# Moving the HGRN sample-state decay and the final rotary add of the queries from the Vector engine to GpSimd

A Trainium2 kernel in raw Bass, reviewed for correctness before it was run.

## The reference

~~~python
import jax, jax.numpy as jnp
from jax import lax
import numpy as np
D_MODEL = 1024
BATCH = 1
SEQ = 512
DEPTH = 2
DEC_BATCH = 8
DEC_SEQ = 16
PAST_LEN = 1024
CHUNK = 64
N_META = 16
Q_BLOCK = 128
EPS = 1e-6
MLA_HEADS = 8
QK_NOPE = 64
QK_ROPE = 32
V_HEAD = 64
Q_LORA = 256
KV_LORA = 128
ROPE_THETA = 10000.0
HG_HEADS = 4
HG_DK = 128
HG_DV = 128
D_FF = 2816
CONV_W = 3
MLA_WIDTH = MLA_HEADS * V_HEAD
HG_KW = HG_HEADS * HG_DK
HG_WIDTH = HG_HEADS * HG_DV
MIX_WIDTH = MLA_WIDTH + HG_WIDTH
IN_WIDTH = Q_LORA + KV_LORA + QK_ROPE + 2 * HG_KW + 2 * HG_WIDTH
kernel_name = 'hymba_mla_hgrn2_convglu_stream_step'
def rmsnorm(x, w):
    xf = x.astype(jnp.float32)
    y = xf * lax.rsqrt(jnp.mean(xf * xf, axis=-1, keepdims=True) + EPS)
    return (y * w.astype(jnp.float32)).astype(x.dtype)
def rope(x, pos):
    half = QK_ROPE // 2
    inv = ROPE_THETA ** (-jnp.arange(half, dtype=jnp.float32) / half)
    ang = pos.astype(jnp.float32)[:, None] * inv
    ang = ang.reshape((ang.shape[0],) + (1,) * (x.ndim - 3) + (half,))
    cos, sin = jnp.cos(ang), jnp.sin(ang)
    xf = x.astype(jnp.float32)
    x1, x2 = xf[..., :half], xf[..., half:]
    return jnp.concatenate([x1 * cos - x2 * sin, x1 * sin + x2 * cos], axis=-1).astype(x.dtype)
def split_in(z):
    sizes = (Q_LORA, KV_LORA, QK_ROPE, HG_KW, HG_KW, HG_WIDTH, HG_WIDTH)
    outs, off = [], 0
    for s in sizes:
        outs.append(z[..., off:off + s])
        off += s
    return outs
def mla_core(q_lat, q_pe, kv_lat, k_pe, q_pos, k_pos):
    scale = (QK_NOPE + QK_ROPE) ** -0.5
    s = (jnp.einsum('bthr,bsr->bhts', q_lat, kv_lat)
         + jnp.einsum('bthp,bsp->bhts', q_pe, k_pe)).astype(jnp.float32) * scale
    allowed = (q_pos // CHUNK)[:, None] >= (k_pos // CHUNK)[None, :]
    s = jnp.where(allowed[None, None], s, -jnp.inf)
    p = jax.nn.softmax(s, axis=-1).astype(kv_lat.dtype)
    return jnp.einsum('bhts,bsr->bthr', p, kv_lat)
def mla_prompt(q_lat, q_pe, kv_lat, k_pe, pos):
    L = q_lat.shape[1]
    outs = []
    for start in range(0, L, Q_BLOCK):
        stop = min(start + Q_BLOCK, L)
        last_chunk = (stop - 1 - N_META) // CHUNK
        kmax = min(L, N_META + (last_chunk + 1) * CHUNK)
        outs.append(mla_core(q_lat[:, start:stop], q_pe[:, start:stop], kv_lat[:, :kmax],
                             k_pe[:, :kmax], pos[start:stop], pos[:kmax]))
    return jnp.concatenate(outs, axis=1)
def hgrn_chunk(S, q, gl, k, v):
    C = q.shape[1]
    G = jnp.cumsum(gl, axis=1)
    G_last = G[:, -1]
    o_inter = jnp.einsum('bthk,bhkv->bthv', q * jnp.exp(G), S)
    tri = jnp.tril(jnp.ones((C, C), dtype=bool))
    diff = G[:, :, None] - G[:, None, :]
    decay = jnp.exp(jnp.where(tri[None, :, :, None, None], diff, -jnp.inf))
    A = jnp.einsum('bthk,btshk,bshk->bhts', q, decay, k)
    o = o_inter + jnp.einsum('bhts,bshv->bthv', A, v)
    S_new = jnp.exp(G_last)[..., None] * S + jnp.einsum('bshk,bshv->bhkv', k * jnp.exp(G_last[:, None] - G), v)
    return S_new, o
def hgrn2(hq, hf, hi, hg, lb, gain, S0, is_prompt):
    B, T, _ = hq.shape
    f32 = jnp.float32
    q = jax.nn.silu(hq.astype(f32)).reshape(B, T, HG_HEADS, HG_DK)
    zf = hf.astype(f32).reshape(B, T, HG_HEADS, HG_DK)
    lbh = lb.reshape(HG_HEADS, HG_DK)
    f = lbh + (1.0 - lbh) * jax.nn.sigmoid(zf)
    gl = jnp.log(f)
    k = (1.0 - lbh) * jax.nn.sigmoid(-zf)
    v = hi.astype(f32).reshape(B, T, HG_HEADS, HG_DV)
    S0 = S0.astype(f32)
    if is_prompt:
        n_pad = (-T) % CHUNK
        n_chunks = (T + n_pad) // CHUNK
        def to_chunks(a):
            a = jnp.pad(a, ((0, 0), (n_pad, 0), (0, 0), (0, 0)))
            return a.reshape(B, n_chunks, CHUNK, HG_HEADS, a.shape[-1]).swapaxes(0, 1)
        def step(S, xs):
            return hgrn_chunk(S, *xs)
        S_new, o = lax.scan(step, S0, (to_chunks(q), to_chunks(gl), to_chunks(k), to_chunks(v)))
        o = o.swapaxes(0, 1).reshape(B, n_chunks * CHUNK, HG_HEADS, HG_DV)[:, n_pad:]
    else:
        S_new, o = hgrn_chunk(S0, q, gl, k, v)
    o = rmsnorm(o, gain) * jax.nn.silu(hg.astype(f32).reshape(B, T, HG_HEADS, HG_DV))
    return o.reshape(B, T, HG_WIDTH).astype(hq.dtype), S_new
def token_mixers(h, pos, p, lb, kv_past, pe_past, past_pos, S0, is_prompt):
    B, T, _ = h.shape
    c_q, c_kv, k_pe, hq, hf, hi, hg = split_in(h @ p['w_in'])
    q = (rmsnorm(c_q, p['q_norm']) @ p['w_uq']).reshape(B, T, MLA_HEADS, QK_NOPE + QK_ROPE)
    q_nope = q[..., :QK_NOPE]
    q_pe = rope(q[..., QK_NOPE:], pos)
    kv_lat = rmsnorm(c_kv, p['kv_norm'])
    k_pe = rope(k_pe, pos)
    q_lat = jnp.einsum('bthd,rhd->bthr', q_nope, p['w_uk'])
    if is_prompt:
        o_lat = mla_prompt(q_lat, q_pe, kv_lat, k_pe, pos)
    else:
        o_lat = mla_core(q_lat, q_pe,
                         jnp.concatenate([kv_past.astype(kv_lat.dtype), kv_lat], axis=1),
                         jnp.concatenate([pe_past.astype(k_pe.dtype), k_pe], axis=1),
                         pos, jnp.concatenate([past_pos, pos]))
    o_a = jnp.einsum('bthr,rhd->bthd', o_lat, p['w_uv']).reshape(B, T, MLA_WIDTH)
    o_b, S_new = hgrn2(hq, hf, hi, hg, lb, p['hg_out_norm'], S0, is_prompt)
    y = jnp.concatenate([o_a, o_b], axis=-1) @ p['w_out']
    return y, kv_lat, k_pe, S_new
def conv_ffn(h, p, buf):
    u = h @ p['w_ffn_up']
    a, v = u[..., :D_FF], u[..., D_FF:]
    T = a.shape[1]
    ext = jnp.concatenate([buf.astype(a.dtype), a], axis=1)
    w = p['ffn_conv_w']
    c = p['ffn_conv_b'] + sum(ext[:, j:j + T] * w[j] for j in range(CONV_W))
    out = (jax.nn.silu(c) * v) @ p['w_ffn_down']
    return out, ext[:, -(CONV_W - 1):]
def layer(x, pos, p, lb, kv_past, pe_past, past_pos, S0, conv_buf, is_prompt):
    h = rmsnorm(x, p['norm_mix_pre'])
    mix, kv_lat, k_pe, S_new = token_mixers(h, pos, p, lb, kv_past, pe_past, past_pos, S0, is_prompt)
    x = x + rmsnorm(mix, p['norm_mix_post'])
    h = rmsnorm(x, p['norm_ffn_pre'])
    f, buf = conv_ffn(h, p, conv_buf)
    x = x + rmsnorm(f, p['norm_ffn_post'])
    return x, kv_lat, k_pe, S_new, buf
def setup_inputs(seed: int = 0) -> dict:
    key = jax.random.key(seed)
    ks = jax.random.split(key, 26)
    f32 = jnp.float32
    def nrm(k, shape, scale=1.0):
        return jax.random.normal(k, shape, f32) * scale
    def gain(k, shape):
        return 1.0 + 0.05 * jax.random.normal(k, shape, f32)
    return {
        'x_prompt': nrm(ks[0], (BATCH, SEQ, D_MODEL)),
        'x_sample': nrm(ks[1], (DEC_BATCH, DEC_SEQ, D_MODEL)),
        'cache_kv_latent': nrm(ks[2], (DEPTH, DEC_BATCH, PAST_LEN, KV_LORA)),
        'cache_k_rope': nrm(ks[3], (DEPTH, DEC_BATCH, PAST_LEN, QK_ROPE)),
        'state_hgrn': nrm(ks[4], (DEPTH, DEC_BATCH, HG_HEADS, HG_DK, HG_DV), 0.5),
        'state_ffn_conv': nrm(ks[5], (DEPTH, DEC_BATCH, CONV_W - 1, D_FF)),
        'meta_tokens': nrm(ks[6], (N_META, D_MODEL)),
        'w_in': nrm(ks[7], (DEPTH, D_MODEL, IN_WIDTH), D_MODEL ** -0.5),
        'norm_mix_pre': gain(ks[8], (DEPTH, D_MODEL)),
        'norm_mix_post': gain(ks[9], (DEPTH, D_MODEL)),
        'q_norm': gain(ks[10], (DEPTH, Q_LORA)),
        'kv_norm': gain(ks[11], (DEPTH, KV_LORA)),
        'w_uq': nrm(ks[12], (DEPTH, Q_LORA, MLA_HEADS * (QK_NOPE + QK_ROPE)), Q_LORA ** -0.5),
        'w_uk': nrm(ks[13], (DEPTH, KV_LORA, MLA_HEADS, QK_NOPE), KV_LORA ** -0.5),
        'w_uv': nrm(ks[14], (DEPTH, KV_LORA, MLA_HEADS, V_HEAD), KV_LORA ** -0.5),
        'hg_lower_bounds': 1.0 + 0.1 * jax.random.normal(ks[15], (DEPTH, HG_KW), f32),
        'hg_out_norm': gain(ks[16], (DEPTH, HG_DV)),
        'w_out': nrm(ks[17], (DEPTH, MIX_WIDTH, D_MODEL), MIX_WIDTH ** -0.5),
        'norm_ffn_pre': gain(ks[18], (DEPTH, D_MODEL)),
        'norm_ffn_post': gain(ks[19], (DEPTH, D_MODEL)),
        'w_ffn_up': nrm(ks[20], (DEPTH, D_MODEL, 2 * D_FF), D_MODEL ** -0.5),
        'ffn_conv_w': nrm(ks[21], (DEPTH, CONV_W, D_FF), CONV_W ** -0.5),
        'ffn_conv_b': nrm(ks[22], (DEPTH, D_FF), 0.01),
        'w_ffn_down': nrm(ks[23], (DEPTH, D_FF, D_MODEL), D_FF ** -0.5),
        'final_norm': gain(ks[24], (D_MODEL,)),
    }
def reference(x_prompt, x_sample, cache_kv_latent, cache_k_rope, state_hgrn, state_ffn_conv,
              meta_tokens, w_in, norm_mix_pre, norm_mix_post, q_norm, kv_norm, w_uq, w_uk, w_uv,
              hg_lower_bounds, hg_out_norm, w_out, norm_ffn_pre, norm_ffn_post, w_ffn_up,
              ffn_conv_w, ffn_conv_b, w_ffn_down, final_norm):
    lb_sm = jax.nn.softmax(hg_lower_bounds.astype(jnp.float32), axis=0)
    lb_all = jnp.cumsum(lb_sm, axis=0) - lb_sm[0]
    B = x_prompt.shape[0]
    Bs, Ts = x_sample.shape[0], x_sample.shape[1]
    meta = jnp.broadcast_to(meta_tokens.astype(x_prompt.dtype)[None], (B, N_META, D_MODEL))
    xp = jnp.concatenate([meta, x_prompt], axis=1)
    pos_p = jnp.arange(xp.shape[1], dtype=jnp.int32) - N_META
    past_pos = jnp.arange(cache_kv_latent.shape[2], dtype=jnp.int32)
    pos_s = cache_kv_latent.shape[2] + jnp.arange(Ts, dtype=jnp.int32)
    xs = x_sample
    p_kv, p_pe, p_S, p_buf = [], [], [], []
    s_kv, s_pe, s_S, s_buf = [], [], [], []
    for l in range(DEPTH):
        p = {'w_in': w_in[l], 'norm_mix_pre': norm_mix_pre[l], 'norm_mix_post': norm_mix_post[l],
             'q_norm': q_norm[l], 'kv_norm': kv_norm[l], 'w_uq': w_uq[l], 'w_uk': w_uk[l],
             'w_uv': w_uv[l], 'hg_out_norm': hg_out_norm[l], 'w_out': w_out[l],
             'norm_ffn_pre': norm_ffn_pre[l], 'norm_ffn_post': norm_ffn_post[l],
             'w_ffn_up': w_ffn_up[l], 'ffn_conv_w': ffn_conv_w[l], 'ffn_conv_b': ffn_conv_b[l],
             'w_ffn_down': w_ffn_down[l]}
        S0_p = jnp.zeros((B, HG_HEADS, HG_DK, HG_DV), jnp.float32)
        buf0_p = jnp.zeros((B, CONV_W - 1, D_FF), xp.dtype)
        xp, kv, pe, S, buf = layer(xp, pos_p, p, lb_all[l], None, None, None, S0_p, buf0_p, True)
        p_kv.append(kv); p_pe.append(pe); p_S.append(S); p_buf.append(buf)
        xs, kv, pe, S, buf = layer(xs, pos_s, p, lb_all[l], cache_kv_latent[l], cache_k_rope[l],
                                   past_pos, state_hgrn[l], state_ffn_conv[l], False)
        s_kv.append(kv); s_pe.append(pe); s_S.append(S); s_buf.append(buf)
    y_prompt = rmsnorm(xp[:, N_META:], final_norm)
    y_sample = rmsnorm(xs, final_norm)
    return (y_prompt, y_sample,
            jnp.stack(p_kv), jnp.stack(p_pe), jnp.stack(p_S), jnp.stack(p_buf),
            jnp.stack(s_kv), jnp.stack(s_pe), jnp.stack(s_S), jnp.stack(s_buf))
_drawn_inputs = setup_inputs
def setup_inputs(seed=0):
    import zlib
    import numpy as np
    out = dict(_drawn_inputs(seed))
    spreads = {}
    factors = {'q_norm': 4.356, 'ffn_conv_b': 6.862}
    for name, (base, spread) in spreads.items():
        noise = np.random.default_rng([zlib.crc32(name.encode()), seed]).standard_normal(out[name].shape)
        drawn = base * np.exp(spread * noise) if base else spread * noise
        out[name] = __import__('jax').numpy.asarray(drawn.astype(out[name].dtype))
    for name, factor in factors.items():
        out[name] = (out[name] * factor).astype(out[name].dtype)
    return out
~~~

## The kernel before

This version passed the check below.

Parts that the change does not touch are left out, as marked.

~~~python
from contextlib import ExitStack
import numpy as np
import concourse.bass as bass
from concourse import mybir
F32 = mybir.dt.float32
F32R = mybir.dt.float32r
U8 = mybir.dt.uint8
BF16 = mybir.dt.bfloat16
ALU = mybir.AluOpType
ACT = mybir.ActivationFunctionType
AX_X = mybir.AxisListType.X
P = 128
D = 1024
KD = D // P
DEPTH = 2
META = 16
SEQ = 512
DB, DT = 8, 16
SAMP = DB * DT
PT = META + SEQ
T = PT + SAMP
HALF = T // 2
PAST = 1024
PC = PAST // P
CH = 64
HM, NOPE, ROPE, VH = 8, 64, 32, 64
QL, KL = 256, 128
HG = 4
FF = 2816
KF = FF // P
FH = KF // 2
EPS = 1e-6
SCALE = float(NOPE + ROPE) ** -0.5
BIG = float(2.0 ** 100)
EXT = PT + 2 + DB * (DT + 2)
LEVELS = [64, 32, 16, 8, 4, 2, 1, 0]
W_PIECE = 1024
N_IN, N_UQ, N_OUT, N_UP, N_DOWN = 20, 2, KD, 2 * FH, FH
PIECES = N_IN + N_UQ + N_OUT + 2 * (N_UP + N_DOWN)
P_UQ = N_IN
P_OUT = P_UQ + N_UQ
P_UP = [P_OUT + N_OUT, P_OUT + N_OUT + N_UP + N_DOWN]
P_DOWN = [p + N_UP for p in P_UP]
RAW, SPL = 2, 3
T_HG = 4
T_UQ = T_HG + 4 * HG
T_UK = T_UQ + HM
T_OUT = T_UK + HM // 2
T_UP = [T_OUT + KD, T_OUT + KD + 2 * FH + KD]
T_DOWN = [t + 2 * FH for t in T_UP]
TILES = T_DOWN[1] + KD
C_MIXPRE, C_MIXPOST, C_FFNPRE, C_FFNPOST = 0, 8, 16, 24
C_QN, C_KVN, C_HGN, C_LB0, C_LB1, C_FIN, C_CB, C_CW = 32, 34, 35, 36, 40, 44, 52, 74
NCOL = C_CW + 3 * KF
def build(nc, a):
    ctx = ExitStack()
    sems = {}
    def sb(stack, name, shape, dt=F32):
        return stack.enter_context(nc.sbuf_tensor(name, shape, dt))
    with ctx:
        def S(name):
            if name not in sems:
                sems[name] = ctx.enter_context(nc.semaphore(name))
            return sems[name]
        X = sb(ctx, "X", [P, KD, T])
        Y = sb(ctx, "Y", [P, KD, T])
# ... lines 67 to 74 left out
        reset = sb(ctx, "reset", [P, T], BF16)
        rope = sb(ctx, "rope", [P, T])
        cols = sb(ctx, "cols", [P, DEPTH, NCOL])
        ind = sb(ctx, "ind", [P, DB])
# ... lines 79 to 85 left out
        R = sb(ctx, "R", [P, T])
        R2 = sb(ctx, "R2", [P, T])
        tmp = sb(ctx, "tmp", [P, 2, T])
        mix = ExitStack()
        kvn = sb(mix, "kvn", [P, T])
        kpe = sb(mix, "kpe", [P, T])
        ob = sb(mix, "ob", [P, HG, T])
        wA = sb(mix, "wA", [P, 1024])
        hg = ExitStack()
        cqh = sb(hg, "cqh", [P, 2, T], F32R)
        cql = sb(hg, "cql", [P, 2, T], F32R)
        gate = sb(hg, "gate", [P, 2, T])
        DE = sb(hg, "DE", [P, 2, T])
        Z = sb(hg, "Z", [P, 2, T])
        Am = sb(hg, "Am", [P, 6 * P])
        vtok = sb(hg, "vtok", [P, 6 * P])
        ktok = sb(hg, "ktok", [P, 6 * P])
        st = sb(hg, "st", [P, 5, P])
        S0 = sb(hg, "S0", [P, 2, DB * P])
        hg.close()
        att = ExitStack()
        ckT = sb(att, "ckT", [P, 2, PAST])
        cpe = sb(att, "cpe", [P, 2, PAST])
        pr = ExitStack()
        KT = sb(pr, "KT", [P, HM, PT])
        vt = sb(pr, "vt", [P, 5, HM * VH])
        Pp_ = sb(pr, "Pp", [P, 3, PT])
        Pt = sq
        mx = sb(pr, "mx", [P, 4, 4])
        mxm = sb(pr, "mxm", [META, 3, HM])
        pr.close()
        sa = ExitStack()
# ... lines 118 to 120 left out
        OL = sb(sa, "OL", [P, HM, SAMP])
        ms = sb(sa, "ms", [P, 2, 8])
        ql = tmp[:, :, :].rearrange("p a n -> p (a n)")[:, 0:DB * HM * DT]
        ntok = cpe[0:DT, 1, :]
        def qpe(b):
# ... lines 126 to 137 left out
        def pb(name):
            return ctx.enter_context(nc.psum_tensor(name, [P, 1024], F32))
        G = [pb("G0"), pb("G1")]
        WA, WB = pb("WA"), pb("WB")
        def halves(ps, n=HALF, p0=0, p1=P):
            return ps[p0:p1, :].rearrange("p (a n) -> p a n", a=2)[:, :, 0:n]
        def two(ap, n=HALF):
            return ap.rearrange("p (a n) -> p a n", n=n)
        def samples(ap, w=DT):
            return ap.rearrange("p (b t) -> p b t", t=w)
        NORM_SQ = [KD, 2, 1, 1, 1, 1, 1, KD, KD, KD]
        N_NORM = len(NORM_SQ)
        N_MIXPRE, N_CQ, N_CKV, N_HG, N_MIXPOST, N_FFNPRE, N_FFNPOST = 0, 1, 2, 3, 7, 8, 9
# ... lines 151 to 164 left out
        LV = len(LEVELS)
        SPLITS = 2 * KD + 2
        def slot_use(tt):
            return tt // 2 + 1
        def piece_end(g):
# ... lines 170 to 184 left out
        UNITS = [(0, -1)] + [(h, j) for h in range(HM) for j in range(4)]
        NU = len(UNITS)
# ... lines 187 to 201 left out
        N_CONST = 6
# ... lines 203 to 210 left out
        def _(sp):
# ... lines 212 to 215 left out
            for g in range(DEPTH * PIECES):
                if g % PIECES == P_OUT + 5:
                    l = g // PIECES
                    latents(l, 2)
# ... lines 220 to 224 left out
                if g >= RAW:
                    sp.wait_ge(S("w_split"), g - RAW + 1)
                sp.dma_start(wraw[:, g % RAW, :], a["wstream"][g // PIECES, g % PIECES])\
                    .then_inc(S(f"w_in{g % RAW}"), 16)
# ... lines 229 to 231 left out
                if g == 1:
                    for t_, name in ((ones, "ones"), (ident, "ident"), (mask_f, "masks"), (reset_f, "reset"),
                                     (rope, "rope"), (ind, "ind")):
                        sp.dma_start(t_[:, :] if len(t_.shape) == 2 else t_[:, :, :], a[name]).then_inc(S("const"), 16)
        @block.gpsimd
        def _(pool):
            pool.memset(zero[:, :], 0.0).then_inc(S("zero"), 1)
            pool.wait_ge(S("zero"), 1)
            zb = zero[:, 0:1].broadcast_to([P, W_PIECE])
            def residual(r):
                for k in range(KD):
                    pool.wait_ge(S("dx"), r * KD + k + 1)
                    pool.tensor_tensor(X[:, k, :], X[:, k, :], tmp[:, k % 2, :], ALU.add).then_inc(S("x"), 1)
            def split_out(l, heads):
                pool.wait_ge(S("tile"), l * TILES + T_UQ)
                for h in heads:
                    n = l * HG + h
                    pool.wait_ge(S("ob"), n + 1)
                    pool.tensor_tensor(Hh[:, 4 + h, :], ob[:, h, :], zero[:, 0:1].broadcast_to([P, T]), ALU.add)\
                        .then_inc(S("ob_hi"), 1)
                    pool.wait_ge(S("ob_hi"), n + 1)
                    pool.tensor_tensor(Hl[:, 4 + h, :], ob[:, h, :], Hh[:, 4 + h, :], ALU.subtract).then_inc(S("ob_split"), 1)
            def normalize(l):
                for u in range(1, NU):
                    n = unit_keys(UNITS[u][1])
                    pool.wait_ge(S("inv_sum"), l * (NU - 1) + u)
                    pp = Pp(u)[:, 0:n]
                    pool.tensor_tensor(pp, pp, mx[:, u % 4, 2:3].broadcast_to([P, n]), ALU.mult).then_inc(S("probs"), 1)
            for g in range(DEPTH * PIECES):
                l, i = divmod(g, PIECES)
                if i == P_OUT + 1:
                    split_out(l, range(HG - 1))
                if i == P_OUT + 2:
                    split_out(l, [HG - 1])
                if i == P_OUT + 3:
                    pool.wait_ge(S("vt"), 5 * l + 1)
                    pool.wait_ge(S("w_split"), g)
                    for x in range(2):
                        if l or x:
                            pool.wait_ge(S("qpe"), 2 * l + x)
                        pool.tensor_copy((acc, R)[x][64:96, 0:512].rearrange("p (b h t) -> p h b t", h=HM, t=DT),
                                               Y[64:96, :, PT + 64 * x:PT + 64 * x + 64].rearrange("p h (b t) -> p h b t", t=DT))\
                            .then_inc(S("qpe"), 1)
                    pool.wait_ge(S("qpe"), 2 * l + 2)
                    normalize(l)
                if i == P_UP[0] + 2:
                    residual(2 * l)
                if l and i == 2:
                    residual(2 * l - 1)
                pool.wait_ge(S(f"w_in{g % RAW}"), 16 * (g // RAW + 1))
                if g >= SPL:
                    pool.wait_ge(S(piece_end(g - SPL)[0]), piece_end(g - SPL)[1])
                raw, hi, lo = wraw[:, g % RAW, :], whi[:, g % SPL, :], wlo[:, g % SPL, :]
                pool.tensor_tensor(hi, raw, zb, ALU.add).then_inc(S("w_hi"), 1)
                pool.wait_ge(S("w_hi"), g + 1)
                pool.tensor_tensor(lo, raw, hi, ALU.subtract).then_inc(S("w_split"), 1)
            residual(2 * DEPTH - 1)
        @block.tensor
        def _(pe):
# ... lines 291 to 295 left out
            def norm_sum(n, ps):
# ... lines 297 to 299 left out
                for x in range(2):
                    m = mm(ps[:, 512 * x:512 * x + HALF], ones[:, :], acc[:, HALF * x:HALF * x + HALF])
                m.then_inc(S("ssum"), 1)
            def square_sum(n, k):
                c = squares(n) + k
                if k == 0 and n == 0:
                    pe.wait_ge(S("const"), 16 * N_CONST)
                elif k == 0:
# ... lines 308 to 313 left out
            def tile_free(tt):
                if tt >= 2:
                    pe.wait_ge(S(f"evac{tt % 2}"), slot_use(tt) - 1)
            def tile(tt, chunks, rh, rl, ready=None, part=None, after=None):
                lo, hi = part or (0, len(chunks))
                if lo == 0:
                    tile_free(tt)
                for i in range(lo, hi):
                    g, c, k = chunks[i]
                    pe.wait_ge(S("w_split"), g + 1)
                    if ready is not None:
                        ready(k)
# ... lines 326 to 367 left out
            def turns(l, h):
                n = l * HG + h
                tv = l * TILES + T_HG + 4 * h
                pe.wait_ge(S(f"evac{tv % 2}"), slot_use(tv))
                pe.wait_ge(S("A_taken"), (n + 1) * LV)
                to_tokens(WA, hv(h)).then_inc(S("v_turned"), 1)
                pe.wait_ge(S("kG"), n + 1)
                to_tokens(WB, hk(h)).then_inc(S("k_turned"), 1)
            def state_sums(l, h):
                n = l * HG + h
# ... lines 378 to 382 left out
                for x in range(2):
                    e = mm(WB[:, 512 * x:512 * x + 512], ktok[:, 512:512 + P],
                           Z[:, :, :].rearrange("p a n -> p (a n)")[:, 512 * x:512 * x + 512])
                e.then_inc(S("dS_sample"), 1)
            def head_out(l, h):
                n = l * HG + h
# ... lines 389 to 468 left out
            def sample_turn(l, b):
# ... lines 470 to 477 left out
                if b:
                    pe.wait_ge(S("s_Pt"), 3 * (l * DB + b))
                    pe.wait_ge(S("ol_taken"), l * DB + b)
                tr(WB[0:DT, 0:P], Ps[:, b % 2, PAST:PAST + DT]).then_inc(S("s_turned"), 1)
            def sample_out(l, b):
                pe.wait_ge(S("s_Pt"), 3 * (l * DB + b + 1))
# ... lines 484 to 491 left out
            for l in range(DEPTH):
# ... lines 493 to 506 left out
                def queries(h):
                    g = g0 + P_UQ + h // 4
                    tile(t0 + T_UQ + h, [(g, 256 * (h % 4) + k * P, k) for k in range(2)], cqh, cql,
                         lambda k: pe.wait_ge(S("hl"), l * SPLITS + KD + 2))
                for h in range(HG):
                    for lv in range(LV):
                        level(l, h, lv)
                        if lv in (2, 5) and h + 1 < HG:
                            head_tile(l, h + 1, 2 + lv // 5)
                        if lv == 2 and h + 1 == HG:
                            queries(2)
                            queries(3)
# ... lines 519 to 523 left out
                    else:
                        q = 0 if h + 2 == HG else HG
                        queries(q)
                        queries(q + 1)
                    pe.wait_ge(S("s0_new"), l * HG + h + 1)
                    norm_sum(n0 + N_HG + h, WB)
                    if h + 2 < HG:
                        head_tile(l, h + 2, 1)
# ... lines 532 to 539 left out
                        e = mm(G[tt % 2][:, 512 * x:512 * x + PT // 2], wA[:, P * p:P * p + P],
                               kvn[:, PT // 2 * x:PT // 2 * x + PT // 2])
                    e.then_inc(S("tile"), 1)
                pe.wait_ge(S("ob"), l * HG + HG)
                for i in range(5):
                    cs = slice(META + P * i, META + P * i + P) if i < 4 else slice(0, META)
                    if i == 4:
                        pe.wait_ge(S("vt"), 5 * l + 1)
                    ps = (WA, WA, WB, WB, WA)[i]
                    c = (0, 512, 0, 512, 0)[i]
                    mm(ps[0:P if i < 4 else META, c:c + 512], kvn[:, cs], wA[:, 512:1024]).then_inc(S("values"), 1)
                pe.wait_ge(S("wB_in"), 16 * (l + 1))
                tile_free(t0 + T_OUT + 1)
                for h in range(HM):
                    e = mm(G[1][:, P * h:P * h + P], cpe[0:NOPE, 0, P * h:P * h + P], Y[0:NOPE, h, PT:T])
                e.then_inc(S("ql_ps"), 1)
                pe.wait_ge(S("vt"), 5 * (l + 1))
                for b in range(DB):
                    e = tr(WB[0:DT, P * b:P * b + P], kvn[:, PT + DT * b:PT + DT * b + DT])
                e.then_inc(S("ql_ps"), 1)
                def out_tile(n, part=None):
                    tile(t0 + T_OUT + n, [(g0 + P_OUT + n, k * P, k) for k in (4, 5, 6, 7, 0, 1, 2, 3)], Hh, Hl,
                         lambda k: pe.wait_ge(S("oas_taken"), l + 1) if k < 4 else pe.wait_ge(S("ob_split"), HG * (l + 1)),
                         part)
                pe.wait_ge(S("vt"), 5 * (l + 1))
                pe.wait_ge(S("maskrows"), 32 * (l + 1))
                tile_free(t0 + T_OUT)
                pe.wait_ge(S("ql"), l + 1)
                pe.wait_ge(S("ntok"), l + 1)
                pe.wait_ge(S("qpe"), 2 * (l + 1))
                for u in range(NU + 4):
                    if u < NU:
                        prompt_scores(l, u)
                    if u >= 4:
                        prompt_out(l, u - 4)
                    if 3 <= u < NU + 3:
                        prompt_turn(l, u - 3)
                    if u in (NU, NU + 1):
                        sample_scores(l, u - NU)
                for b in range(DB + 2):
                    if b < DB:
                        if b >= 2:
# ... lines 582 to 613 left out
        def _(act):
# ... lines 615 to 633 left out
            def square_x(n, k, src):
# ... lines 635 to 637 left out
                did(f(sq[:, c % 2, :], src, ACT.Square), "sq")
            def rstd(n, ps, width, dst):
                if by_pe(n):
                    act.wait_ge(S("sq_summed"), adder[squares(n + 1) - 1][1])
# ... lines 642 to 648 left out
            def split_x(l, n, c_w, ready):
                for k in range(KD):
                    ready(k)
                    did(f(Hh[:, k, :], X[:, k, :], ACT.Copy, scale=cols[:, l, c_w + k:c_w + k + 1]), "hh")
                    square_x(n, k, X[:, k, :])
            def hi_part(n, dst, src):
                act.wait_ge(S("hf"), n + 1)
                did(f(dst, src, ACT.Copy), "hh")
            def take(tt, dst, src=None, func=ACT.Copy, **kw):
                act.wait_ge(S("tile"), tt + 1)
                return f(dst, halves(G[tt % 2]) if src is None else src, func, **kw)
            def evac(tt, ins):
                did(ins, f"evac{tt % 2}", slot_use(tt))
            for l in range(DEPTH):
# ... lines 663 to 673 left out
                for i in range(2):
                    act.dma_start(S0[:, i, :], a["s0"][l, i]).then_inc(S(f"s0_in{i}"), 16)
                for i, src in enumerate((DE[:, 0, :], DE[:, 1, :], kvn[:, :])):
                    n, k = (n0 + N_CQ, i) if i < 2 else (n0 + N_CKV, 0)
                    act.wait_ge(S(f"evac{(t0 + i) % 2}"), slot_use(t0 + i))
                    square_x(n, k, src)
                rstd(n0 + N_CQ, WA, QL, R2)
# ... lines 681 to 684 left out
                act.dma_start(a["o_kv"][l], kvn[:, :]).then_inc(S("out"), 16)
                act.wait_ge(S("kpe"), l + 1)
                act.dma_start(a["o_kpe"][l], kpe[64:96, :]).then_inc(S("out"), 16)
                def gates(h):
                    n, th = l * HG + h, t0 + T_HG + 4 * h
                    act.wait_ge(S(f"evac{(th + 2) % 2}"), slot_use(th + 2))
                    act.wait_ge(S(f"evac{(th + 3) % 2}"), slot_use(th + 3))
                    if n:
                        act.wait_ge(S("gated"), 2 * n)
# ... lines 694 to 699 left out
                    did(f(hG(h), hG(h), ACT.Ln, scale=lbs[:, l, 1, h:h + 1], bias=lbs[:, l, 0, h:h + 1]), "gl_")
                def q_nope(h):
                    tt = t0 + T_UQ + h
                    act.wait_ge(S("tile"), tt + 1)
                    did(f(two(Y[0:64, h, :]), halves(G[tt % 2], p1=64), ACT.Copy, scale=SCALE), "q_nope")
                gates(0)
                for h in range(HG):
# ... lines 707 to 735 left out
                    rstd(n0 + N_HG + h, WB, P, R2)
                    act.wait_ge(S("s0_new"), n + 1)
                    act.dma_start(a["o_sst"][l, h], S0[:, h % 2, :]).then_inc(S(f"sst_out{h % 2}"), 16)
                    if 1 <= h < HG - 1:
                        act.wait_ge(S(f"sst_out{(h - 1) % 2}"), 16 * (2 * l + (h - 1) // 2 + 1))
                        act.dma_start(S0[:, (h - 1) % 2, :], a["s0"][l, h + 1]).then_inc(S(f"s0_in{(h - 1) % 2}"), 16)
                act.dma_start(Y[96:100, :, :], a["qrows"]).then_inc(S("maskrows"), 16)
                for h in range(HG + 2, HM):
# ... lines 744 to 850 left out
        def _(dve):
# ... lines 852 to 859 left out
            def op(kind):
# ... lines 861 to 863 left out
                return go
            tt_, ts, stt, cp = (op(k) for k in (dve.tensor_tensor, dve.tensor_scalar, dve.scalar_tensor_tensor,
                                                dve.tensor_copy))
            scan, fill, keep, rmax, rsum, recip, mark = (op(k) for k in (
                dve.tensor_tensor_scan, dve.memset, dve.copy_predicated, dve.reduce_max, dve.reduce_sum,
                dve.reciprocal, dve.engine_nop))
            def step(ins):
                did(ins, "dve")
            def evac(tt, ins):
                did(ins, f"evac{tt % 2}", slot_use(tt))
            step(fill(eps[:, :], EPS))
            step(fill(Am[:, :], 0.0))
# ... lines 876 to 878 left out
            def add_square(n, k, first):
                c = squares(n) + k
                dve.wait_ge(S("sq"), c + 1)
                if first:
                    if sums(n):
                        dve.wait_ge(S("ssum"), sums(n))
                    did(cp(acc[:, :], sq[:, c % 2, :]), "sq_added")
                else:
                    did(tt_(acc[:, :], acc[:, :], sq[:, c % 2, :], ALU.add), "sq_added")
            def col(l, c):
                return cols[:, l, c:c + 1]
            def split_cq(l):
                for k in range(2):
                    did(stt(tmp[:, k, :], DE[:, k, :], col(l, C_QN + k), R2[:, :], ALU.mult, ALU.mult), "hf")
                for k in range(2):
                    dve.wait_ge(S("hh"), l * SPLITS + KD + k + 1)
                    did(tt_(cql[:, k, :], tmp[:, k, :], cqh[:, k, :], ALU.subtract), "hl")
            def rest_of_x(l, base, c_w, k):
                dve.wait_ge(S("hh"), base + k + 1)
                did(stt(Hl[:, k, :], X[:, k, :], col(l, c_w + k), Hh[:, k, :], ALU.mult, ALU.subtract), "hl")
            def rotate(tt, dst, scale=1.0):
                ps = G[tt % 2]
                step(stt(two(tmp[64:96, 0, :]), halves(ps, HALF, 96, P), scale, two(rope[96:P, :]), ALU.mult, ALU.mult))
                evac(tt, stt(two(dst), halves(ps, HALF, 64, 96), scale, two(rope[64:96, :]), ALU.mult, ALU.mult))
                dve.wait_ge(S(f"evac{tt % 2}"), slot_use(tt))
                return tt_(dst, dst, tmp[64:96, 0, :], ALU.add)
            def residual(l, n, c_w, r, then):
                dve.wait_ge(S("rstd"), n + 1)
                for k in range(KD + 2):
                    if k < KD:
                        if k >= 2:
                            dve.wait_ge(S("x"), r * KD + k - 1)
                        did(stt(tmp[:, k % 2, :], Y[:, k, :], col(l, c_w + k), R[:, :], ALU.mult, ALU.mult), "dx")
                    if k >= 2 and then:
                        then(k - 2)
                did(mark(), "R_used")
            def scaled(tt, dst):
                dve.wait_ge(S("tile"), tt + 1)
                evac(tt, tt_(two(dst), halves(G[tt % 2]), two(R[:, :]), ALU.mult))
            def hg_diff(l, h, lv):
                n, m, G_, d = l * HG + h, LEVELS[lv], hG(h), DE[:, lv % 2, :]
                g1, g2, ref = sub_halves(G_, m)
                d1, d2, _ = sub_halves(d, m)
                step(tt_(d1, ref, g1, ALU.subtract))
                did(tt_(d2, g2, ref, ALU.subtract), "D")
            def hg_decayed(l, h, lv):
                n, m = l * HG + h, LEVELS[lv]
                dve.wait_ge(S("E"), n * (LV + 1) + lv + 1)
                e1, e2, _ = sub_halves(DE[:, lv % 2, :], m)
                z1, z2, _ = sub_halves(Z[:, lv % 2, :], m)
                k1, _, _ = sub_halves(hk(h), m)
# ... lines 930 to 932 left out
            def hg_take(l, h, lv):
# ... lines 934 to 936 left out
                if m <= 8:
                    step(keep(Am[:, 512:640], mk, WB[:, bank:bank + P]))
                    step(keep(Am[0:META, 640:640 + META], mk[0:META, 0:META],
                                             WB[0:META, bank + P:bank + P + META]))
                did(keep(Am[:, 0:512].rearrange("p (j t) -> p j t", j=4),
                                    mk.rearrange("p (a t) -> p a t", a=1).broadcast_to([P, 4, P]),
                                    WA[:, bank:bank + 512].rearrange("p (j t) -> p j t", j=4)), "A_taken")
            for l in range(DEPTH):
                t0, n0 = l * TILES, l * N_NORM
                if l == 0:
                    for k in range(KD):
                        rest_of_x(l, 0, C_MIXPRE, k)
                if l == 0:
                    dve.wait_ge(S("const"), 16 * N_CONST)
                    step(cp(reset[:, :], reset_f))
                    step(cp(masks[:, :, :].rearrange("p (a b) t -> p a (b t)", a=2), mask_f))
                    dve.wait_ge(S("lb_sig"), 2)
                    step(fill(lbs[:, 0, 0, :], 0.0))
                    step(fill(lbs[:, 0, 1, :], 1.0))
                step(fill(Am[:, :], 0.0))
                dve.wait_ge(S("rstd"), n0 + N_MIXPRE + 1)
                for i, dst in enumerate((DE[:, 0, :], DE[:, 1, :], kvn[:, :])):
                    scaled(t0 + i, dst)
                add_square(n0 + N_CQ, 0, True)
                add_square(n0 + N_CQ, 1, False)
                dve.wait_ge(S("tile"), t0 + 4)
                step(rotate(t0 + 3, kpe[64:96, :]))
                did(tt_(kpe[64:96, :], kpe[64:96, :], R[64:96, :], ALU.mult), "kpe")
                scaled(t0 + T_HG, hv(0))
                dve.wait_ge(S("rstd"), n0 + N_CQ + 1)
                split_cq(l)
                did(mark(), "R2_used")
                add_square(n0 + N_CKV, 0, True)
                scaled(t0 + T_HG + 1, hk(0))
                scaled(t0 + T_HG + 2, hq(0))
                dve.wait_ge(S("rstd"), n0 + N_CKV + 1)
                did(stt(kvn[:, :], kvn[:, :], col(l, C_KVN), R2[:, :], ALU.mult, ALU.mult), "kvn")
                did(mark(), "R2_used")
                scaled(t0 + T_HG + 3, gate[:, 0, :])
                def gated(h):
                    n = l * HG + h
                    dve.wait_ge(S("sig"), 3 * (n + 1))
                    step(ts(hk(h), hk(h), lbs[:, l, 1, h:h + 1], None, ALU.mult))
                    did(tt_(hq(h), hq(h), tmp[:, 0, :], ALU.mult), "gated")
                    did(tt_(gate[:, h % 2, :], gate[:, h % 2, :], tmp[:, 1, :], ALU.mult), "gated")
                    dve.wait_ge(S("gl_"), n + 1)
                    step(scan(hG(h), reset[:, :], hG(h), 0.0, ALU.mult, ALU.add))
                def queries(h):
                    dve.wait_ge(S("q_nope"), l * HM + h + 1)
                    step(rotate(t0 + T_UQ + h, Y[64:96, h, :], SCALE))
                def finish(h):
                    dve.wait_ge(S("rstd"), n0 + N_HG + h + 1)
                    did(tt_(ob[:, h, :], ob[:, h, :], R2[:, :], ALU.mult), "ob")
                    did(mark(), "R2_used")
                gated(0)
                for h in range(HG):
                    n, th = l * HG + h, t0 + T_HG + 4 * (h + 1)
                    for i in range(LV + 2):
                        if i < LV - 1:
                            hg_diff(l, h, i)
                        if 1 <= i < LV:
                            hg_decayed(l, h, i - 1)
                        if i == LV - 1:
                            G_, d = hG(h), DE[:, 0, :]
                            step(tt_(d[:, 0:META], G_[:, META - 1:META].broadcast_to([P, META]), G_[:, 0:META],
                                     ALU.subtract))
                            for lo, hi_, w in ((META, PT, P), (PT, T, DT)):
                                g3 = G_[:, lo:hi_].rearrange("p (b t) -> p b t", t=w)
                                e = tt_(d[:, lo:hi_].rearrange("p (b t) -> p b t", t=w),
                                        g3[:, :, w - 1:w].broadcast_to([P, (hi_ - lo) // w, w]), g3, ALU.subtract)
                                did(e, "dve" if lo == META else "D")
                        if i in (1, 3, 5, 8) and h + 1 < HG:
                            x = (1, 3, 5, 8).index(i)
                            scaled(th + x, (hv(h + 1), hk(h + 1), hq(h + 1), gate[:, (h + 1) % 2, :])[x])
                        elif i in (1, 3, 5):
                            queries(i // 2)
                            if i == 5:
                                queries(3)
                        if i == 3 and h:
                            finish(h - 1)
                        if i >= 2:
                            hg_take(l, h, i - 2)
                    dve.wait_ge(S("E"), n * (LV + 1) + LV + 1)
                    did(tt_(hk(h), hk(h), DE[:, 0, :], ALU.mult), "kG")
                    did(tt_(hq(h), hq(h), DE[:, 1, :], ALU.mult), "qG")
                    dve.wait_ge(S("tok"), 2 * n + 1)
                    did(tt_(Z[:, :, :].rearrange("p a n -> p (a n)")[:, 0:DB * P].rearrange("p (b v) -> p b v", b=DB),
                            vtok[:, 512:640].rearrange("p (a v) -> p a v", a=1).broadcast_to([P, DB, P]),
                            ind[:, :].rearrange("p (b a) -> p b a", a=1).broadcast_to([P, DB, P]), ALU.mult), "v_apart")
                    if h + 2 == HG:
                        did(mark(), "R_used")
                    dve.wait_ge(S("dS"), n + 1)
                    if n:
                        dve.wait_ge(S("pst_out"), 16 * n)
                    did(cp(st[:, 0, :], WA[:, 512:640]), "state")
                    for j in range(4):
                        dve.wait_ge(S("state"), 5 * n + j + 1)
                        e_ = META + P * (j + 1) - 1
                        did(stt(st[:, j + 1, :], st[:, j, :], DE[:, 1, e_:e_ + 1], WA[:, P * j:P * j + P], ALU.mult, ALU.add), "state")
                    if h + 1 < HG:
                        gated(h + 1)
                    c = squares(n0 + N_HG + h)
                    dve.wait_ge(S("o"), n + 1)
                    dve.wait_ge(S("sq"), c + 1)
                    gt = gate[:, h % 2, :]
                    s3 = S0[:, h % 2, :].rearrange("p (b v) -> p b v", b=DB)
                    for (p0, p1), (a0, a1) in (((0, 512), (META, PT)), ((512, 512 + META), (0, META))):
                        step(stt(ob[:, h, a0:a1], WA[:, p0:p1], col(l, C_HGN), gt[:, a0:a1], ALU.mult, ALU.mult))
                    step(stt(ob[:, h, PT:T], WA[:, 640:640 + SAMP], col(l, C_HGN), gt[:, PT:T], ALU.mult, ALU.mult))
                    step(tt_(s3, s3, DE[:, 1, PT:T].rearrange("p (b t) -> p b t", t=DT)[:, :, DT - 1:DT]
                             .broadcast_to([P, DB, P]), ALU.mult))
                    dve.wait_ge(S("dS_sample"), n + 1)
                    did(tt_(S0[:, h % 2, :], S0[:, h % 2, :], WB[:, :], ALU.add), "s0_new")
                    c = squares(n0 + N_HG + h)
                    dve.wait_ge(S("sq"), c + 1)
                    dve.wait_ge(S("ssum"), sums(n0 + N_HG + h))
                    did(mark(), "o_taken")
                    did(cp(acc[:, :], sq[:, c % 2, :]), "sq_added")
                queries(HG)
                queries(HG + 1)
                finish(HG - 1)
                for h in range(HG + 2, HM):
                    queries(h)
                dve.wait_ge(S("sst_out0"), 16 * 2 * (l + 1))
                dve.wait_ge(S("sst_out1"), 16 * 2 * (l + 1))
                dve.wait_ge(S("pst_out"), 16 * HG * (l + 1))
                step(cp(KT[64:96, :, :], kpe[64:96, 0:PT].rearrange("p (a n) -> p a n", a=1).broadcast_to([32, HM, PT])))
                for i in range(5):
                    dve.wait_ge(S("values"), 5 * l + i + 1)
                    ps = (WA, WA, WB, WB, WA)[i]
                    c = (0, 512, 0, 512, 0)[i]
                    np_ = P if i < 4 else META
                    did(cp(vt[0:np_, i, :], ps[0:np_, c:c + 512]), "vt")
                dve.wait_ge(S("ql_ps"), 2 * l + 1)
                did(cp(ql.rearrange("p (b h t) -> p h b t", h=HM, t=DT),
                       G[1][:, :].rearrange("p (h b t) -> p h b t", h=HM, t=DT)), "ql")
                for u in range(NU + 4):
                    if u < NU:
                        j = UNITS[u][1]
                        ps = (WA, G[0])[u % 2]
                        dve.wait_ge(S("scores"), l * NU + u + 1)
                        if j < 0:
                            s3 = ps[0:META, 0:P].rearrange("p (h k) -> p h k", h=HM)
                            p3 = Pp(0)[0:META, 0:P].rearrange("p (h k) -> p h k", h=HM)
                            step(rmax(mxm[:, 0, :], s3, AX_X))
                            did(tt_(p3, s3, mxm[:, 0, :].rearrange("p (h a) -> p h a", a=1)
                                    .broadcast_to([META, HM, META]), ALU.subtract), "max")
                        else:
                            did(rmax(mx[:, u % 4, 0:1], ps[:, 0:unit_keys(j)], AX_X, negate=True), "max")
                    if 1 <= u < NU + 1:
                        v = u - 1
                        dve.wait_ge(S("exp"), l * NU + v + 1)
                        if v == 0:
                            step(rsum(mxm[:, 1, :], p3, AX_X))
                            step(recip(mxm[:, 2, :], mxm[:, 1, :]))
                            did(tt_(p3, p3, mxm[:, 2, :].rearrange("p (h a) -> p h a", a=1)
                                    .broadcast_to([META, HM, META]), ALU.mult), "probs_meta")
                        else:
                            did(recip(mx[:, v % 4, 2:3], mx[:, v % 4, 1:2]), "inv_sum")
                    if u >= 4:
                        v = u - 4
                        h, j = UNITS[v]
                        dve.wait_ge(S("oa"), l * NU + v + 1)
                        o = (WB, G[1])[v % 2][0:VH, 640:640 + P]
                        if j < 0:
                            for par in range(2):
                                rows = slice(64 * par, 64 * par + 64)
                                o4 = o.rearrange("p (g a t) -> p a g t", g=4, a=2)[:, par, :, :]
                                step(cp(Hh[rows, 0:4, 0:META], o4))
                                did(tt_(Hl[rows, 0:4, 0:META], o4, Hh[rows, 0:4, 0:META], ALU.subtract),
                                    "oa_taken" if par else "dve")
                        else:
                            rows, q0 = slice(64 * (h % 2), 64 * (h % 2) + 64), META + P * j
                            step(cp(Hh[rows, h // 2, q0:q0 + P], o))
                            did(tt_(Hl[rows, h // 2, q0:q0 + P], o, Hh[rows, h // 2, q0:q0 + P], ALU.subtract), "oa_taken")
                for b in range(DB + 2):
# ... lines 1113 to 1137 left out
                for n in range(KD):
                    add_square(n0 + N_MIXPOST, n, n == 0)
                dve.wait_ge(S(f"evac{(t0 + T_OUT + KD - 1) % 2}"), slot_use(t0 + T_OUT + KD - 1))
                residual(l, n0 + N_MIXPOST, C_MIXPOST, 2 * l,
                         lambda k: rest_of_x(l, l * SPLITS + KD + 2, C_FFNPRE, k))
# ... lines 1143 to 1199 left out
def layouts(x):
# ... lines 1201 to 1250 left out
    pos = np.concatenate([np.arange(PT) - META, PAST + np.tile(np.arange(DT), DB)]).astype(f)
# ... lines 1252 to 1272 left out
CONV = 3
OUTS = {
# ... lines 1275 to 1277 left out
def kernel(**inputs):
# ... lines 1279 to 1282 left out
    aps = {n[3:]: nc.dram_tensor(n, v.shape, mybir.dt.from_np(v.dtype), kind="ExternalInput").ap() for n, v in arrays.items()}
    for n, shape in OUTS.items():
        aps[n] = nc.dram_tensor(n, shape, F32, kind="ExternalOutput").ap()
# ... lines 1286 to 1300 left out
~~~

## The change

The change takes two pieces of elementwise SBUF work off the Vector engine, which is busy during the HGRN heads. The in-place decay of the eight sample states becomes `decay_state` on GpSimd, fed by a small copy `dec` of the last decay columns, and the Vector engine adds the new sums later in `new_state`. The last add of the query rotation becomes `add_rotated` on GpSimd, with the two rows of `tmp` used alternately so that the Vector engine can rotate the next head meanwhile. New semaphores `dec`, `s0_decayed` and `rotated` tie the two engines to each other and to the matmuls that read the results.

~~~diff
--- before.py
+++ after.py
@@ -101,8 +101,9 @@
         vtok = sb(hg, "vtok", [P, 6 * P])
         ktok = sb(hg, "ktok", [P, 6 * P])
         st = sb(hg, "st", [P, 5, P])
         S0 = sb(hg, "S0", [P, 2, DB * P])
+        dec = sb(hg, "dec", [P, DB])
         hg.close()
         att = ExitStack()
         ckT = sb(att, "ckT", [P, 2, PAST])
         cpe = sb(att, "cpe", [P, 2, PAST])
@@ -241,8 +242,29 @@
             def residual(r):
                 for k in range(KD):
                     pool.wait_ge(S("dx"), r * KD + k + 1)
                     pool.tensor_tensor(X[:, k, :], X[:, k, :], tmp[:, k % 2, :], ALU.add).then_inc(S("x"), 1)
+            def decay_state(l, h):
+                n = l * HG + h
+                pool.wait_ge(S("dec"), n + 1)
+                pool.wait_ge(S("o"), n + 1)
+                s3 = S0[:, h % 2, :].rearrange("p (b v) -> p b v", b=DB)
+                pool.tensor_tensor(s3, s3, dec[:, :].rearrange("p (b a) -> p b a", a=1).broadcast_to([P, DB, P]),
+                                   ALU.mult).then_inc(S("s0_decayed"), 1)
+            def add_rotated(l, heads, g):
+                pool.wait_ge(S("w_split"), g)
+                if heads[0]:
+                    pool.wait_ge(S("s0_decayed"), (l + 1) * HG)
+                    if heads[0] > HG:
+                        pool.wait_ge(S("ob_split"), (l + 1) * HG)
+                else:
+                    pool.wait_ge(S("s0_decayed"), (l + 1) * HG - 1)
+                for h in heads:
+                    tt = l * TILES + T_UQ + h
+                    pool.wait_ge(S(f"evac{tt % 2}"), slot_use(tt))
+                    pool.tensor_tensor(Y[64:96, h, :], Y[64:96, h, :], tmp[64:96, h % 2, :], ALU.add)\
+                        .then_inc(S("rotated"), 1)
+                    pool.wait_ge(S("rotated"), l * HM + h + 1)
             def split_out(l, heads):
                 pool.wait_ge(S("tile"), l * TILES + T_UQ)
                 for h in heads:
                     n = l * HG + h
@@ -258,12 +280,19 @@
                     pp = Pp(u)[:, 0:n]
                     pool.tensor_tensor(pp, pp, mx[:, u % 4, 2:3].broadcast_to([P, n]), ALU.mult).then_inc(S("probs"), 1)
             for g in range(DEPTH * PIECES):
                 l, i = divmod(g, PIECES)
+                for h in range(HG):
+                    if i == (T_HG + 11, T_HG + 15, P_UQ + 1, P_OUT + 2)[h]:
+                        decay_state(l, h)
+                if i == P_OUT:
+                    add_rotated(l, range(HG), g)
                 if i == P_OUT + 1:
                     split_out(l, range(HG - 1))
                 if i == P_OUT + 2:
+                    add_rotated(l, (HG, HG + 1), g)
                     split_out(l, [HG - 1])
+                    add_rotated(l, (HG + 2, HG + 3), g)
                 if i == P_OUT + 3:
                     pool.wait_ge(S("vt"), 5 * l + 1)
                     pool.wait_ge(S("w_split"), g)
                     for x in range(2):
@@ -548,8 +577,9 @@
                     ps = (WA, WA, WB, WB, WA)[i]
                     c = (0, 512, 0, 512, 0)[i]
                     mm(ps[0:P if i < 4 else META, c:c + 512], kvn[:, cs], wA[:, 512:1024]).then_inc(S("values"), 1)
                 pe.wait_ge(S("wB_in"), 16 * (l + 1))
+                pe.wait_ge(S("q_nope"), HM * (l + 1))
                 tile_free(t0 + T_OUT + 1)
                 for h in range(HM):
                     e = mm(G[1][:, P * h:P * h + P], cpe[0:NOPE, 0, P * h:P * h + P], Y[0:NOPE, h, PT:T])
                 e.then_inc(S("ql_ps"), 1)
@@ -565,8 +595,9 @@
                 pe.wait_ge(S("maskrows"), 32 * (l + 1))
                 tile_free(t0 + T_OUT)
                 pe.wait_ge(S("ql"), l + 1)
                 pe.wait_ge(S("ntok"), l + 1)
+                pe.wait_ge(S("rotated"), HM * (l + 1))
                 pe.wait_ge(S("qpe"), 2 * (l + 1))
                 for u in range(NU + 4):
                     if u < NU:
                         prompt_scores(l, u)
@@ -895,14 +926,12 @@
                     did(tt_(cql[:, k, :], tmp[:, k, :], cqh[:, k, :], ALU.subtract), "hl")
             def rest_of_x(l, base, c_w, k):
                 dve.wait_ge(S("hh"), base + k + 1)
                 did(stt(Hl[:, k, :], X[:, k, :], col(l, c_w + k), Hh[:, k, :], ALU.mult, ALU.subtract), "hl")
-            def rotate(tt, dst, scale=1.0):
+            def rotate(tt, dst, scale=1.0, slot=0):
                 ps = G[tt % 2]
-                step(stt(two(tmp[64:96, 0, :]), halves(ps, HALF, 96, P), scale, two(rope[96:P, :]), ALU.mult, ALU.mult))
+                step(stt(two(tmp[64:96, slot, :]), halves(ps, HALF, 96, P), scale, two(rope[96:P, :]), ALU.mult, ALU.mult))
                 evac(tt, stt(two(dst), halves(ps, HALF, 64, 96), scale, two(rope[64:96, :]), ALU.mult, ALU.mult))
-                dve.wait_ge(S(f"evac{tt % 2}"), slot_use(tt))
-                return tt_(dst, dst, tmp[64:96, 0, :], ALU.add)
             def residual(l, n, c_w, r, then):
                 dve.wait_ge(S("rstd"), n + 1)
                 for k in range(KD + 2):
                     if k < KD:
@@ -959,9 +988,10 @@
                     scaled(t0 + i, dst)
                 add_square(n0 + N_CQ, 0, True)
                 add_square(n0 + N_CQ, 1, False)
                 dve.wait_ge(S("tile"), t0 + 4)
-                step(rotate(t0 + 3, kpe[64:96, :]))
+                rotate(t0 + 3, kpe[64:96, :])
+                step(tt_(kpe[64:96, :], kpe[64:96, :], tmp[64:96, 0, :], ALU.add))
                 did(tt_(kpe[64:96, :], kpe[64:96, :], R[64:96, :], ALU.mult), "kpe")
                 scaled(t0 + T_HG, hv(0))
                 dve.wait_ge(S("rstd"), n0 + N_CQ + 1)
                 split_cq(l)
@@ -982,9 +1012,16 @@
                     dve.wait_ge(S("gl_"), n + 1)
                     step(scan(hG(h), reset[:, :], hG(h), 0.0, ALU.mult, ALU.add))
                 def queries(h):
                     dve.wait_ge(S("q_nope"), l * HM + h + 1)
-                    step(rotate(t0 + T_UQ + h, Y[64:96, h, :], SCALE))
+                    if h >= 2:
+                        dve.wait_ge(S("rotated"), l * HM + h - 1)
+                    rotate(t0 + T_UQ + h, Y[64:96, h, :], SCALE, h % 2)
+                def new_state(h):
+                    n = l * HG + h
+                    dve.wait_ge(S("s0_decayed"), n + 1)
+                    dve.wait_ge(S("dS_sample"), n + 1)
+                    did(tt_(S0[:, h % 2, :], S0[:, h % 2, :], WB[:, :], ALU.add), "s0_new")
                 def finish(h):
                     dve.wait_ge(S("rstd"), n0 + N_HG + h + 1)
                     did(tt_(ob[:, h, :], ob[:, h, :], R2[:, :], ALU.mult), "ob")
                     did(mark(), "R2_used")
@@ -993,8 +1030,10 @@
                     n, th = l * HG + h, t0 + T_HG + 4 * (h + 1)
                     for i in range(LV + 2):
                         if i < LV - 1:
                             hg_diff(l, h, i)
+                        if i == 0 and h:
+                            new_state(h - 1)
                         if 1 <= i < LV:
                             hg_decayed(l, h, i - 1)
                         if i == LV - 1:
                             G_, d = hG(h), DE[:, 0, :]
@@ -1038,21 +1077,20 @@
                     c = squares(n0 + N_HG + h)
                     dve.wait_ge(S("o"), n + 1)
                     dve.wait_ge(S("sq"), c + 1)
                     gt = gate[:, h % 2, :]
-                    s3 = S0[:, h % 2, :].rearrange("p (b v) -> p b v", b=DB)
                     for (p0, p1), (a0, a1) in (((0, 512), (META, PT)), ((512, 512 + META), (0, META))):
                         step(stt(ob[:, h, a0:a1], WA[:, p0:p1], col(l, C_HGN), gt[:, a0:a1], ALU.mult, ALU.mult))
                     step(stt(ob[:, h, PT:T], WA[:, 640:640 + SAMP], col(l, C_HGN), gt[:, PT:T], ALU.mult, ALU.mult))
-                    step(tt_(s3, s3, DE[:, 1, PT:T].rearrange("p (b t) -> p b t", t=DT)[:, :, DT - 1:DT]
-                             .broadcast_to([P, DB, P]), ALU.mult))
-                    dve.wait_ge(S("dS_sample"), n + 1)
-                    did(tt_(S0[:, h % 2, :], S0[:, h % 2, :], WB[:, :], ALU.add), "s0_new")
+                    if n:
+                        dve.wait_ge(S("s0_decayed"), n)
+                    did(cp(dec[:, :].rearrange("p (b a) -> p b a", a=1), samples(DE[:, 1, PT:T])[:, :, DT - 1:DT]), "dec")
                     c = squares(n0 + N_HG + h)
                     dve.wait_ge(S("sq"), c + 1)
                     dve.wait_ge(S("ssum"), sums(n0 + N_HG + h))
                     did(mark(), "o_taken")
                     did(cp(acc[:, :], sq[:, c % 2, :]), "sq_added")
+                new_state(HG - 1)
                 queries(HG)
                 queries(HG + 1)
                 finish(HG - 1)
                 for h in range(HG + 2, HM):
@@ -1067,8 +1105,9 @@
                     c = (0, 512, 0, 512, 0)[i]
                     np_ = P if i < 4 else META
                     did(cp(vt[0:np_, i, :], ps[0:np_, c:c + 512]), "vt")
                 dve.wait_ge(S("ql_ps"), 2 * l + 1)
+                dve.wait_ge(S("rotated"), HM * (l + 1))
                 did(cp(ql.rearrange("p (b h t) -> p h b t", h=HM, t=DT),
                        G[1][:, :].rearrange("p (h b t) -> p h b t", h=HM, t=DT)), "ql")
                 for u in range(NU + 4):
                     if u < NU:
~~~

## The check

The check is the build for the chip, then a run in the instruction-level simulator with its race detector on. The run must end, and the outputs must be finite and agree with the reference within bounds. The ways it can end:

A. it passes
B. a data race: two accesses to the same memory (SBUF, PSUM or DRAM) that nothing orders, a PSUM bank conflict among them
C. a semaphore race: a wait that different increments can meet, or an increment or clear that is not ordered with a wait and can change what the wait sees
D. deadlock or hang: instructions wait on each other for ever, whether the build finds the cycle, the simulator stops, or the run times out
E. NaN or inf turns up in an output or on the way
F. wrong values: finite, but they differ from the reference by more than the check allows
G. a read of memory that was never written or still holds another tile's data, or an access out of bounds
H. the build refuses the kernel: no space, an operand or instruction that the hardware rules do not allow, or a check of the builder such as low-precision accumulation
I. the chip stops the program with an error

## The review, before the run

**S0.** The tensor engine reads it in `head_out`, GpSimd scales it, the Vector engine adds WB, and a DMA stores it. `decay_state` waits for `dec` and `o` at n+1. `new_state` waits for `s0_decayed` and `dS_sample` at n+1. The store and the reload still hang on `s0_new`. Safe.

**dec.** It is written after `dve.wait_ge(S("s0_decayed"), n)`, so the previous read is over. DE[:, 1] may then be overwritten, because GpSimd reads only the copy. By size, dec sits 46208 bytes into the `hg` area, inside `Pp_` slot 1 (45632 to 47744). The first probabilities come after `rotated` at HM·(l+1), which GpSimd raises after the last decay. Safe. The area grows by 32 bytes and still ends below the end of the `pr` buffers, so space is no concern.

**WB and Z.** `s0_new` now comes after `o_taken`. The tensor engine still waits for `s0_new` itself before `norm_sum(..., WB)`. `new_state(h - 1)` runs at i == 0, before `hg_decayed` writes Z at i == 1, so the `dS_sample` wait still protects Z.

**tmp and Y.** Head h uses tmp row h % 2. From h = 2 it waits for `rotated` ≥ 8l + h − 1, which is exactly the add of head h − 2. GpSimd waits for `evac` of the tile, raised by the second of the two rotation writes. `ql` aliases tmp and is written only after `rotated` reaches 8(l+1). The prompt scores wait for the same count. The `qpe` copies follow on GpSimd, which has waited for each `rotated`.

**Kpe rotation.** The explicit `evac` wait before the add is gone. The Trainium skill's Vector engine page says program order alone does not make a same-engine read-after-write safe. However, `add_square` already chains acc from op to op with no explicit wait. `did` also takes `slot_use(tt)`, which is useful mainly if `op` waits for the last instruction. The hidden wrapper very likely covers this add.

**Deadlock, GpSimd against the weight stream.** The positions are 15, 19, 21 and 24.
- Before piece 15, pieces 0–14 are split. Head 0 needs at most piece 12 before `o`, and `gated(1)` needs pieces 8–11.
- Before piece 19, head 1 needs pieces up to 16, and piece 18 needs only tile 15 finished.
- Before piece 21, head 2 needs pieces 16–19. Piece 20 waits for tile 17, which follows decay 1.
- At piece 22, `add_rotated` of heads 0–3 needs `queries(2)` and `queries(3)` at i == 5. These wait for rotated 1 and 2, which are served in order.
- Before piece 24, head 3 needs piece 20, already split. Then heads 4 and 5, `finish(3)`, `split_out` of head 3, and heads 6 and 7 follow in an order the Vector engine matches.

No cycle appears in the visible code.

**Counts.** `s0_decayed` and `dec` rise 4 per layer and `rotated` rises 8. All waits use those totals, and layer 1 offsets are n = 4..7 and 8 + h. TILES is 100, so `slot_use` parity carries over.

**GpSimd self-order.** The 32-partition adds first wait for `w_split`, `s0_decayed` or `ob_split`. This suits the skill's GPSIMD page, which says consecutive Pool instructions are no barrier between its cores. No operand is in PSUM.

**Shapes and numerics.** `dec` as [128, 8, 1] broadcasts to [128, 8, 128]. Both rotary operands are partitions 64–96 with all 656 columns written. The arithmetic is the same fp32 multiply and add.

**Least trust.** The hidden part of the sync engine's loop. `s0_new` of head 3 now needs weight pieces 22 and 23 to be split first. If the sync engine blocked at or before piece 23 on the end of the query tiles, that would become a cycle. The visible stall is at `P_OUT + 5`, which is late enough.

Chances: A 0.75, B 0.08, C 0.02, D 0.10, E 0.01, F 0.02, G 0.01, H 0.01, I 0.00.

Forecast: A

## The result

The version passed the check.

## An earlier try

An earlier version of this change failed with a data race:

~~~text
RaceCondition: Single-core race (core 0)
WRITE(tmp) without proper synchronization with prior op READ(tmp) which is Pool instruction #73, but this WRITE is only synchronized with Pool instructions through #70.
Prior Instruction I-681 :  PL TensorTensor wait:S[evac0]>=14 out=[dt.float32@Y_set+339808:[[5248, 32], [1, 656]]] in=[dt.float32@Y_set+339808:[[5248, 32], [1, 656]], dt.float32@tmp_set+83968:[[1312, 32], [1, 656]]] op=AluOpType.add  update:S[rotated]++1
Current Instruction I-18846 : DVE TensorCopy wait:S[vt]>=5 out=[dt.float32@tmp_set:[[1312, 128], [16, 8], [128, 8], [1, 16]]] in=[dt.float32@G1_set:[[1024, 128], [1, 1024]]]  update:S[ql]++1
~~~

From that version to this one:

~~~diff
--- before.py
+++ after.py
@@ -1100,18 +1100,19 @@
                 dve.wait_ge(S("pst_out"), 16 * HG * (l + 1))
                 step(cp(KT[64:96, :, :], kpe[64:96, 0:PT].rearrange("p (a n) -> p a n", a=1).broadcast_to([32, HM, PT])))
                 for i in range(5):
                     dve.wait_ge(S("values"), 5 * l + i + 1)
                     ps = (WA, WA, WB, WB, WA)[i]
                     c = (0, 512, 0, 512, 0)[i]
                     np_ = P if i < 4 else META
                     did(cp(vt[0:np_, i, :], ps[0:np_, c:c + 512]), "vt")
                 dve.wait_ge(S("ql_ps"), 2 * l + 1)
+                dve.wait_ge(S("rotated"), HM * (l + 1))
                 did(cp(ql.rearrange("p (b h t) -> p h b t", h=HM, t=DT),
                        G[1][:, :].rearrange("p (h b t) -> p h b t", h=HM, t=DT)), "ql")
                 for u in range(NU + 4):
                     if u < NU:
                         j = UNITS[u][1]
                         ps = (WA, G[0])[u % 2]
                         dve.wait_ge(S("scores"), l * NU + u + 1)
                         if j < 0:
                             s3 = ps[0:META, 0:P].rearrange("p (h k) -> p h k", h=HM)
~~~

## Why

The version passed, so each new hand-over between the Vector engine and GpSimd held in the simulator.

**The ql copy over tmp.** This is the place that the earlier try decides. `ql` is a view of `tmp`, and `add_rotated` on GpSimd now reads `tmp[64:96, h % 2, :]`.

The prior access in the race message waits for `evac0` at 14. With `T_UQ` = 20 and `slot_use(tt)` = tt // 2 + 1, that is tile 26, head 6 of layer 0. The offsets agree: 339808 − 64·5248 = 3936 = 6·656, and the `tmp` offset 83968 = 64·1312 is row 0.

Without the extra wait, the Vector engine's last wait on `rotated` in that layer is in `queries(7)`. It asks for 7 − 1 = 6, which covers heads 0 to 5. The adds of heads 6 and 7 were unordered against the copy. `dve.wait_ge(S("rotated"), HM * (l + 1))` asks for all eight. It is the only line that separates the two versions, and the race is gone. It also covers heads 0 and 1 of layer 1, which have no `rotated` wait in `queries`.

**The two rows of tmp.** From head 2 on, head h waits for `l * HM + h - 1`, the count after the add of head h − 2, the previous reader of the same row. Leaving the wait out would let the row be rewritten under GpSimd's read. Asking for h + 1 would hang: in `queries(h)` the wait stands before the rotation that raises `evac`, and GpSimd waits for that `evac` before its add.

**Y.** The prompt scores follow `pe.wait_ge(S("rotated"), HM * (l + 1))` on the tensor engine. The `qpe` copies run on GpSimd after it has waited for each `rotated` count itself.

**S0 and dec.** `decay_state` waits for `o`, the wait that stood before the scaling of S0 in the old version too, and for `dec`, so the factors are there. `new_state` waits for `s0_decayed`. The next write of `dec` waits for `s0_decayed` at n. Because `dec` is a copy, later writes of `DE[:, 1, :]` cannot reach GpSimd's operand.

**The place of new_state.** The tensor engine waits for `s0_new` of head h before `norm_sum(n0 + N_HG + h, WB)`, and only afterwards reaches the levels of head h + 1. The Vector engine runs `new_state(h - 1)` at `if i == 0 and h:`, before it takes any level of the new head. Placed after `hg_take`, it would sit behind results that the tensor engine would not yet have issued. Placed after `hg_decayed` at i == 1, the write of Z would lose the `dS_sample` wait that stands before it, though the wait for `o` of the old head covers the reads of Z too. Neither variant was run.

**GpSimd's place in the weight stream.** Decays stand before pieces 15, 19, 21 and 24, and the adds before 22 and 24. At piece 24 the order is decay 3, adds 4 and 5, split of head 3, adds 6 and 7. The Vector engine's order is `new_state(HG - 1)`, heads 4 and 5, `finish(HG - 1)`, heads 6 and 7, so each wait is met by something already reachable. The run ended.

**Not settled.** `rotate` lost its explicit `evac` wait before the kpe add. The bodies of `op` and `did` are left out, so the pass shows that the simulator's race detector raised nothing on the add, but not which line orders it. Whether `pe.wait_ge(S("q_nope"), HM * (l + 1))` was needed is not shown either. No time was measured.

## On a chip

The kpe add reads what the Vector instruction just before it wrote; the Trainium skill's Vector engine page says program order alone does not make this safe, and any wait that covers it lies in left-out code. The GPSIMD page says consecutive Pool instructions do not order the cores against each other, but the new Pool operations keep input and output on the same partitions, so by that page's split of the partitions each core reads only its own. No chip run is shown.

## The review in hindsight

The forecast was right. The deciding step was this one: "`ql` aliases tmp and is written only after `rotated` reaches 8(l+1)". The earlier try failed exactly where that wait was missing, and the review closed it together with the row reuse in `queries`.

The piece-by-piece walk against deadlock also held, including the point that `s0_new` of head 3 now needs pieces 22 and 23 to be split first.

Two small flaws remain. The review never mentions the added `q_nope` wait on the tensor engine. For `tmp` it lists the rotation and `ql` but not the gate values that `gated` reads from both rows. Visible code closes that case within a layer: `gated(3)` precedes the write of `dec` for head 2, `decay_state` waits for that `dec`, and `new_state(2)` waits for its `s0_decayed` before the first `queries`.

On the kpe add, "very likely covers" was a fair mark for code that is left out.

## What to carry to other kernels

When the last reader of a scratch buffer moves to another engine, find every later writer of those bytes, views under another name included, and give each a wait for the last read unless an earlier wait already covers it. A double-buffer wait that lags by two leaves the last two reads uncovered at the end of the loop; the race here was on head 6 of eight. Check also that each new wait stands, in its engine's program order, after everything the other engine needs in order to raise it.
